# A change to a kernel

A Trainium2 kernel in raw Bass. Each change is traced through the code before it is run; then its result is given, and at the end why.

## The inputs

From the reference program:

~~~python
D_MODEL = 1024
BATCH = 1
SEQ = 512
DEPTH = 2
N_META = 16
NORM_EPS = 1e-6
SSM_D_INNER = 2 * D_MODEL
SSM_HEAD_DIM = 64
SSM_HEADS = SSM_D_INNER // SSM_HEAD_DIM
SSM_GROUPS = 4
SSM_HEADS_PER_GROUP = SSM_HEADS // SSM_GROUPS
SSM_STATE = 128
SSM_CONV = 4
SSM_CHUNK = 256
SSM_CONV_DIM = SSM_D_INNER + 2 * SSM_GROUPS * SSM_STATE
SSM_IN_DIM = SSM_D_INNER + SSM_CONV_DIM + SSM_HEADS
SB_HEAD_DIM = 64
SB_HEADS = D_MODEL // SB_HEAD_DIM
SB_WIDTH = SB_HEADS * SB_HEAD_DIM
SB_Q_BLOCK = 128
D_FF = 256 * ((8 * D_MODEL // 3 + 255) // 256)
FFN_CONV = 3
CHUNK = 64
LEFT_CHUNKS = 8
BAND = LEFT_CHUNKS + 1
ATTN_HEAD_DIM = 64
ATTN_HEADS = D_MODEL // ATTN_HEAD_DIM
MAX_REL = 256
DN_HEAD_DIM = 128
DN_HEADS = D_MODEL // DN_HEAD_DIM
DN_WIDTH = DN_HEADS * DN_HEAD_DIM
CONV_K = 4
D_FF_2 = 4 * D_MODEL
EPS = 1e-6
N_MIXERS = 2
N_ATTN_LAYERS = (DEPTH + 1) // 2
N_DN_LAYERS = DEPTH // 2
_drawn_inputs = setup_inputs
def setup_inputs(seed=0):
    out = dict(first_inputs(seed))
    for name, value in second_inputs(seed + 1).items():
        if name != "x":
            out[name + "_2"] = value
    return out
def setup_inputs(seed=0):
    import zlib
    import numpy as np
    out = dict(_drawn_inputs(seed))
    spreads = {}
    factors = {'kv_norm': 4.79,
     'sb_norm': 8.0,
     'ffn_norm': 2.884,
     'ffn_conv_b': 2.796,
     'attn_norm_2': 8.0,
     'attn_rel_bias_2': 4.111,
     'dn_norm_2': 3.619,
     'dn_head_norm_2': 6.276,
     'mlp_norm_2': 3.118,
     'final_norm_2': 2.872}
    for name, (base, spread) in spreads.items():
        noise = np.random.default_rng([zlib.crc32(name.encode()), seed]).standard_normal(out[name].shape)
        drawn = base * np.exp(spread * noise) if base else spread * noise
        out[name] = jnp.asarray(drawn.astype(out[name].dtype))
    for name, factor in factors.items():
        out[name] = (out[name] * factor).astype(out[name].dtype)
    return out
~~~

## The kernel

This version passes the check below. Parts that the changes do not touch are left out, as marked.

~~~python
from contextlib import ExitStack
import concourse.bass as bass
from concourse import mybir
F32 = mybir.dt.float32
F32R = mybir.dt.float32r
ACT = mybir.ActivationFunctionType
ALU = mybir.AluOpType
AX = mybir.AxisListType.X
P = 128
D = 1024
KT = D // P
META = 16
SEQ = 512
LA = META + SEQ
# ... lines 15 to 65 left out
LBLK = [(128 * i, min(P, LA - 128 * i), LA - 128 * i) for i in range(5)]
LOFF = [0, 528, 928, 1200, 1344]
LT_IN = SEQ + 4
LPK = 1360
LBANK = [[(0, 0, 0, 256), (1, 0, 256, 272)], [(2, 0, 128, 400)], [(3, 0, 256, 272)],
         [(3, 272, 384, 144)], [(3, 416, 512, 16)]]
SBANK = [[(0, 0, 0, 416), (1, 400, 416, 112)], [(1, 0, 128, 400)], [(2, 0, 256, 272)],
         [(2, 272, 384, 144)], [(2, 416, 512, 16)]]
def build_program(nc, slabs, params, x_in, rel_in, consts_in, out):
    ctx = ExitStack()
    with ctx:
        sems = {}
        def S(name):
            if name not in sems:
                sems[name] = ctx.enter_context(nc.semaphore(name))
            return sems[name]
# ... lines 82 to 94 left out
        xl, _ = place("x_lo", [P, KT, LA], F32R)
# ... lines 96 to 101 left out
        X, X0 = place("mix_x", [P, 16, LA])
        B, B0 = place("mix_b", [P, 5, D])
# ... lines 104 to 118 left out
        neg_ones = cst[:, P:2 * P]
        neg_tri = cst[:, 2 * P:3 * P]
# ... lines 121 to 129 left out
        ps = ctx.enter_context(nc.psum_tensor("ps", [P, 8, 512], F32))
# ... lines 131 to 141 left out
        def col(name, k=0, rows=slice(0, P)):
            return par[rows, PARAM_AT[name] + k:PARAM_AT[name] + k + 1]
# ... lines 144 to 180 left out
        def gemm(pe, name, hi, lo, T, blocks=KT, ready=None, between=None, norm=None):
            s0, t0, kgs = SLAB0[name], TILE0[name], KGS[name]
            def body(j, i):
                slot, kg = (s0 + j) % RING, j % kgs
                tslot = (t0 + j // kgs) % 2
                pe.wait_ge(S("w_lo"), s0 + j + 1 + 4 * i)
# ... lines 187 to 216 left out
        def blocks_pe(pe, s, bank, hi, lo, b0, b1, k0, start, stop, T=LA):
# ... lines 218 to 226 left out
        def gemm_lead(pe, name, hi, lo, k, ready, T):
            s0, t0 = SLAB0[name], TILE0[name]
            def part(j, b0, b1):
                for b in range(b0, b1):
                    if j == 0:
                        pe.wait_ge(ready[0], ready[1] + b + 1)
                    mm = blocks_pe(pe, s0 + j, 2 * ((t0 + j) % 2), hi, lo, b, b + 1, b, b == 0, b == k - 1, T)
                return mm
            for j in range(2):
                pe.wait_ge(S("w_lo"), s0 + j + 1)
# ... lines 237 to 240 left out
            for j in range(2, KT):
                pe.wait_ge(S("w_lo"), s0 + j + 1)
# ... lines 243 to 276 left out
        def residual_dve(dve, name, T, split=None, join=False):
            s0, kgs = SLAB0[name], KGS[name]
            def lows(u):
                for kg in range(kgs):
                    s = s0 + u * kgs + kg
                    if s + AHEAD < N_SLABS:
                        slab_lo(dve, s)
            for u in range(KT):
                if not join:
                    lows(u)
                dve.wait_ge(S("slab_done"), s0 + (u + 1) * kgs)
# ... lines 288 to 309 left out
        def residual_act(act, name, T, n=None, split=None, join=False, first=0):
            s0, kgs = SLAB0[name], KGS[name]
            for u in range(KT):
                for kg in range(kgs):
                    s = s0 + u * kgs + kg
                    if s >= s0 + first and s + AHEAD < N_SLABS:
# ... lines 316 to 549 left out
        later_r = take("later", P, dt=F32R)
        dt_in = take("dt_in", LA)
        ext = sb("ssdc_ext", SSM_HEADS, META, at=C0 + (LA + 2 * P) * 4)
# ... lines 553 to 563 left out
        cbx = take("cb_ext", GROUPS, META)
        cbc = take("cb_corner", GROUPS, META)
        into = sb("ssd_into", 2, LA - P, at=CST_AT + 4 * 4 * P)
        corner = sb("ssd_corner", SSM_HEADS, META, at=RVAR_AT)
# ... lines 568 to 575 left out
        CHUNK = ((0, P), (P, P), (2 * P, P), (3 * P, P + META))
        Y_BANK, E_BANK, PREP_BANK = 2, 6, 7
        CB, BT, X_T, U = 0, 1, 2, 7
# ... lines 579 to 585 left out
        def packed(i, t):
            return LOFF[i] + t - LBLK[i][0]
# ... lines 588 to 603 left out
        def ssd_pe(pe):
# ... lines 605 to 611 left out
            def rows_to_tokens():
                for g in range(GROUPS):
                    pe.matmul(ps[:, 6, 320 + META * g:336 + META * g], bc_t[:, g, 384:SEQ], bc_t[:, GROUPS + g, SEQ:LA],
                              start=True, stop=True)
                for g in range(GROUPS):
                    pe.matmul(ps[0:META, 6, 384 + META * g:400 + META * g], bc_t[:, g, SEQ:LA],
# ... lines 618 to 620 left out
                for i, (s0, n, _) in enumerate(LBLK):
                    pe.transpose(ps[0:n, 7, 32 * i:32 * i + 32], source_rows[:, s0:s0 + n], ident[R32, R32])
# ... lines 623 to 625 left out
            def bcast(hh):
                if hh >= 2:
                    pe.wait_ge(S("ssd_exp"), bc_no(hh - 2))
                b0, pick = bc_bank(hh), pick_r[:, hh:hh + 1].to_broadcast((P, P))
                pe.matmul(ps[:, b0, :], pick, a_two[:, 0:SEQ], start=True, stop=False, skip_group_check=True)
                mm = pe.matmul(ps[:, b0, :].rearrange("p (a t) -> p a t", a=4), sel_r[:],
                               later_r[:].rearrange("p (a t) -> p a t", a=1).to_broadcast((P, 4, P)),
                               start=False, stop=True, skip_group_check=True)
# ... lines 634 to 640 left out
            def prep(g, k):
# ... lines 642 to 644 left out
                if k == CB:
                    for s0, n, _ in LBLK[:4]:
                        mm = pe.matmul(ps[:, b, s0:s0 + P], bc_t[:, g, s0:s0 + P], bc_t[:, GROUPS + g, s0:s0 + P],
# ... lines 648 to 651 left out
                elif k < U:
                    s0, n, _ = LBLK[k - X_T]
                    for f in range(4):
                        mm = pe.transpose(ps[0:n, b, P * f:P * f + P], X[:, 4 * g + f, s0:s0 + n], ident[:])
# ... lines 656 to 660 left out
            def y_pair(p):
# ... lines 662 to 668 left out
                for i in range(4):
                    for po, d, hh in both:
                        pe.matmul(ps[po:po + 64, Y_BANK, P * i:P * i + P], x_tok[:, g % 2, i, d:d + 64],
                                  dec[:, hh % 4, P * i:P * i + P], start=True, stop=True, skip_group_check=True)
                for po, d, hh in both:
                    pe.matmul(ps[po:po + 64, Y_BANK + 1, 0:META], x_tok[:, g % 2, 3, d:d + 64], ext[:, hh, :],
                              start=True, stop=False, skip_group_check=True)
                for po, d, hh in both:
                    pe.matmul(ps[po:po + 64, Y_BANK + 1, 0:META], x_tok[0:META, g % 2, 4, d:d + 64], corner[0:META, hh, :],
                              start=False, stop=True, skip_group_check=True)
                if p % 4 == 0:
                    pe.wait_ge(S("ssd_prep_taken"), PREPS * (g + 1))
                for c in range(3):
                    t0, n = CHUNK[c + 1]
                    mm = pe.matmul(ps[:, Y_BANK + 1, META + t0 - P:META + t0 - P + n], st_t[:, g % 2, c, f:f + P],
                                   bc_t[:, GROUPS + g, t0:t0 + n], start=True, stop=True, skip_group_check=True)
# ... lines 685 to 756 left out
        def ssd_act(act):
# ... lines 758 to 769 left out
            conv_stage_act(act, "xs", 8, "ssd_conv_b", 32, LA, lambda k: tile_of(X, k, LA))
# ... lines 771 to 774 left out
            def factors():
# ... lines 776 to 778 left out
                v = corner[0:META, :, :]
# ... lines 780 to 788 left out
            def pick_pair(p):
                op = act.activation(pick2[:, p % 2, :].rearrange("p (a n) -> p a n", a=2),
                                    pick_r[:, 2 * p:2 * p + 2].rearrange("p (a o) -> p a o", o=1).to_broadcast((P, 2, 64)),
# ... lines 792 to 809 left out
            def group_hi(g, f):
                t = 4 * g + f
                act.wait_ge(S("hg_full"), t + 1)
                act.activation(hg_hi[:, t, :], X[:, t, :], ACT.Copy).then_inc(S("hg_hi"), 1)
            def take_prep(g, k):
# ... lines 815 to 820 left out
                elif k < U:
                    n = LBLK[k - X_T][1]
# ... lines 823 to 826 left out
            def square_y(g, f):
# ... lines 828 to 833 left out
                act.activation(sqb[:] if f else gsq[g % 2][:], X[:, t, :], ACT.Square).then_inc(S("ssd_gsq"), 1)
            for j in range(XT):
                if j:
                    slab_hi(act, Z0 + j)
                if j == 2:
# ... lines 839 to 841 left out
                    for rows, k in ((R32, 0), (R_LO, SSM_HEADS), (R_NONE, 0)):
                        act.activation(pick_r[rows, :], ident[rows, k:k + SSM_HEADS], ACT.Copy)
# ... lines 844 to 900 left out
        def ssd_dve(dve):
# ... lines 902 to 915 left out
            def decay_rows():
# ... lines 917 to 926 left out
                dve.tensor_scalar(a_two[R_NONE, :], ones[R_NONE, 0:1].to_broadcast((P - 2 * SSM_HEADS, LA)), 0.0, None,
# ... lines 928 to 934 left out
                dve.tensor_tensor(last_rows, head.rearrange("p (h o) -> p h o", o=1).to_broadcast((SSM_HEADS, SSM_HEADS, META)),
                                  a_rows[R32, SEQ:LA].rearrange("p (o t) -> p o t", o=1)
                                  .to_broadcast((SSM_HEADS, SSM_HEADS, META)), ALU.mult).then_inc(S("ssd_scan"), 1)
# ... lines 938 to 942 left out
            def tokens():
                dve.wait_ge(S("ssd_rows_t"), 1)
                dve.tensor_copy(a_tok[:, 0:4, :].rearrange("p a b -> p (a b)"), ps[:, 7, 0:128])
                dve.tensor_copy(a_tok[0:META, 4, :], ps[0:META, 7, 128:160]).then_inc(S("ssd_tok"), 1)
                dve.tensor_copy(cbx[:].rearrange("p g t -> p (g t)"), ps[:, 6, 320:384])
                dve.tensor_copy(cbc[0:META, :, :].rearrange("p g t -> p (g t)"), ps[0:META, 6, 384:448])
# ... lines 949 to 952 left out
                for t, n, i in ((ext, P, 3), (corner, META, 4)):
                    dve.tensor_tensor(t[0:n, :, :], ps[0:n, 5, :].rearrange("p (h t) -> p h t", h=SSM_HEADS),
                                      a_tok[0:n, i, :].rearrange("p (h o) -> p h o", o=1)
                                      .to_broadcast((n, SSM_HEADS, META)), ALU.subtract)
                dve.tensor_scalar(a_neg[:], a_tok[:, 0:4, :], -1.0, None, ALU.mult).then_inc(S("ssd_tok"), 1)
                dve.wait_ge(S("ssd_tok"), 2)
                dve.tensor_tensor(corner[0:META, :, :], corner[0:META, :, :],
                                  later_r[0:META, 0:META].bitcast(F32).rearrange("p (o t) -> p o t", o=1)
                                  .to_broadcast((META, SSM_HEADS, META)), ALU.add).then_inc(S("ssd_tok"), 1)
            def corners():
                dve.wait_ge(S("ssd_split"), 5)
                for t, cb, n in ((ext, cbx, P), (corner, cbc, META)):
                    for g in range(GROUPS):
                        v = t[0:n, HPG * g:HPG * g + HPG, :]
                        dve.tensor_tensor(v, v, cb[0:n, g, :].rearrange("p (o t) -> p o t", o=1)
                                          .to_broadcast((n, HPG, META)), ALU.mult)
            def carry(g, c):
# ... lines 970 to 972 left out
                dve.tensor_tensor(heads8(st_t[:, g % 2, c, :]), heads8(st_t[:, g % 2, c - 1, :]),
                                  e_tot[:, c - 1, HPG * g:HPG * g + HPG].rearrange("p (e o) -> p e o", o=1)
                                  .to_broadcast((P, HPG, 64)), ALU.mult).then_inc(S("ssd_carried"), 1)
# ... lines 976 to 985 left out
            def take_y(p):
# ... lines 987 to 990 left out
                dve.scalar_tensor_tensor(X[:, p, :], X[:, p, :], skip, y[:, 0:LA], ALU.mult, ALU.add)
                dve.tensor_tensor(into[:, p % 2, :], ps[:, Y_BANK + 1, META:META + LA - P], into[:, p % 2, :], ALU.mult)\
                   .then_inc(S("ssd_y_taken"), 1)
            def add_into(p):
                dve.wait_ge(S("ssd_y_taken"), p + 1)
                dve.tensor_tensor(X[:, p, P:LA], X[:, p, P:LA], into[:, p % 2, :], ALU.add).then_inc(S("ssd_gated"), 1)
            def gate_y(p):
# ... lines 998 to 1000 left out
                dve.tensor_tensor(X[:, p, :], X[:, p, :], z_t[:, p, :], ALU.mult).then_inc(S("ssd_gated"), 1)
            def group_full(g, f):
                t = 4 * g + f
                dve.wait_ge(S("ssd_grs"), g + 1)
                dve.scalar_tensor_tensor(X[:, t, :], X[:, t, :], col("ssd_gate_norm", t), rstd[:], ALU.mult,
                                         ALU.mult).then_inc(S("hg_full"), 1)
            def group_lo(g, f):
                t = 4 * g + f
                dve.wait_ge(S("hg_hi"), t + 1)
                dve.tensor_tensor(hg_lo[:, t, :], X[:, t, :], hg_hi[:, t, :].bitcast(F32),
# ... lines 1011 to 1085 left out
        def ssd_pool(pool):
# ... lines 1087 to 1094 left out
            def weigh(g, c):
# ... lines 1096 to 1100 left out
                pool.tensor_tensor(heads8(st_t[:, g % 2, c, :]), heads8(x_tok[:, g % 2, c, :]),
                                   w_tok[:, c, HPG * g:HPG * g + HPG].rearrange("p (e o) -> p e o", o=1)
                                   .to_broadcast((P, HPG, 64)), ALU.mult).then_inc(S("ssd_xw"), 1)
# ... lines 1104 to 1118 left out
        sp_t = take("softplus", 2, LPK)
        sw_t = take("weights", 2, LPK)
        sp_lo = sb("sb_softplus_lo", 2, LPK, dt=F32R, at=PAD_AT)
        sp_hi0 = sb("sb_softplus_hi0", LBLK[0][2], dt=F32R, at=SQB_AT)
        sp_hi1 = sb("sb_softplus_hi1", LOFF[4] - LOFF[1], dt=F32R, at=CST_AT + 4 * 4 * P)
        tri_r = sb("sb_tri", P, dt=F32R, at=SQA_AT + 4 * LBLK[1][2])
        SP_SPLIT = ((sp_hi1[:, LOFF[2] - LOFF[1]:LOFF[4] - LOFF[1]], LOFF[2], LOFF[4], 0),
                    (sp_hi1[:, 0:LOFF[2] - LOFF[1]], LOFF[1], LOFF[2], 1),
                    (sp_hi0[:, 416:LOFF[1]], 416, LOFF[1], 1),
                    (sp_hi0[:, 0:416], 0, 416, 2))
        run_t = {1: sb("sb_run1", LBLK[1][2], at=SQA_AT), 2: sb("sb_run2", LBLK[2][2], at=RVAR_AT),
                 3: sb("sb_run3", LBLK[3][2], at=RVAR_AT + 4 * LBLK[2][2])}
        q_swap = sb("sb_q_swap", LA - P, at=CST_AT + 4 * 12 * P)
        o_hi = sb("o_hi", KT, LA, dt=F32R, at=X0)
        o_lo = sb("o_lo", KT, LA, dt=F32R, at=X0 + KT * LA * 4)
        SB_PARTS = [((4, 3, 2), ((4, 2, 416, 512, 16), (3, 2, 272, 384, 144), (2, 2, 0, 256, 272)),
                     ((P, 2, 0, LOFF[2], 416), (META, 2, 416, LOFF[4], 16)),
                     ((P, LOFF[2], LOFF[4]), (META, LOFF[4], LPK))),
                    ((1,), ((1, 1, 0, 128, 400), (0, 1, 400, 416, 112)),
                     ((P, 1, 0, LOFF[1], 400), (P, 1, 400, 416, 112)), ((P, 416, LOFF[2]),)),
                    ((0,), ((0, 0, 0, 0, 416),), ((P, 0, 0, 0, 416),), ((P, 0, 416),))]
        NH = 16
        SV, TV0 = SLAB0["vq"], TILE0["vq"]
        def sb_base(hh):
            return 2 + 3 * (hh % 2)
        def k_swap(f):
            c = P * ((f + 4) % KT)
            return B[:, 0:2, c:c + P]
        def v_tile(f):
            return TV0 + 3 * f
        def q_tile(f):
            return TV0 + 3 * f + (1 if f < 2 else 2)
        def vt_tile(f):
            return TV0 + 3 * f + (2 if f < 2 else 1)
        def vt_bank(f):
            return 0 if f else 4
        V_BANK, Q_BANK = (2, 6), (0, 0)
        O_PIECES = ((0, 0, 0, 256), (1, 0, 256, 272))
        def sb_pe(pe):
            gemm(pe, "k", xh, xl, LA, ready=(S("x_lo"), 16), norm=2)
            def v_half(f, half, bank):
                s = SV + 2 * f
                if half == 0:
                    pe.wait_ge(S("w_lo"), s + 1)
                    if f == 0:
                        pe.wait_ge(S("tile_taken"), v_tile(0) + 1)
                    elif f > 1:
                        pe.wait_ge(S("tile_taken"), 2 + v_tile(f))
                mm = blocks_pe(pe, s, bank, xh, xl, 4 * half, 4 * half + 4, 4 * half, half == 0, half == 1)
                if half:
                    mm.then_inc(S("slab_done"), 1)
            def q_half(f, half, bank):
                s = SV + 2 * f + 1
                if half == 0:
                    pe.wait_ge(S("w_lo"), s + 1)
                    if f == 0:
                        pe.wait_ge(S("tile_taken"), q_tile(0) + 1)
                    else:
                        pe.wait_ge(S("tile_taken"), 2 + q_tile(f))
                    pe.wait_ge(S("x_lo"), 32)
                mm = blocks_pe(pe, s, bank, mh, ml, 4 * half, 4 * half + 4, 4 * half, half == 0, half == 1)
                if half:
                    mm.then_inc(S("slab_done"), 1)
            def v_transposes(f):
                pe.wait_ge(S("tile_taken"), 2 + v_tile(f) + 1)
                for i, (s0, n, _) in enumerate(LBLK):
                    mm = pe.transpose(ps[0:n, vt_bank(f) + i // 4, P * (i % 4):P * (i % 4) + P], X[:, 15, s0:s0 + n], ident[:])
                mm.then_inc(S("sb_vt"), 1)
            def logits(hh):
                f, po, b0 = hh // 2, 64 * (hh % 2), sb_base(hh)
                pe.wait_ge(S("tile_taken"), 2 + (vt_tile(0) if hh == 0 else v_tile(1) if hh == 1 else q_tile(f)) + 1)
                if hh >= 2:
                    pe.wait_ge(S("sb_o"), hh - 1)
                if hh % 2 == 0:
                    pe.wait_ge(S("swapped"), 64 * (f + 1))
                own, other = slice(po, po + 64), slice(64 - po, P - po)
                def block(i, piece, start):
                    s0, n, _ = LBLK[i]
                    bk, c, t, m = SBANK[i][piece]
                    if i in (1, 2):
# ... lines 1199 to 1205 stand in the diff
                block(0, 0, True)
                pe.wait_ge(S("sb_block4"), hh + 1)
                block(2, 0, False).then_inc(S("sb_logits"), 1)
                pe.wait_ge(S("block1"), hh + 1)
                block(0, 1, False).then_inc(S("sb_logits"), 1)
            def subtract_sums(hh):
                b0 = sb_base(hh)
                for k, (_, pieces, _, _) in enumerate(SB_PARTS):
                    pe.wait_ge(S("sb_masked"), 3 * hh + k + 1)
# ... lines 1215 to 1235 stand in the diff
                po, b0 = 64 * (hh % 2), sb_base(hh)
                pe.wait_ge(S("sb_min"), 3 * hh + 3)
# ... lines 1238 to 1249 stand in the diff
                s, t = SLAB0[f"sb_out{r}"] + u // 2, TILE0[f"sb_out{r}"] + u
                if u % 2 == 0:
                    pe.wait_ge(S("w_lo"), s + 1)
                pe.wait_ge(S("tile_taken"), t + (2 if all_taken else 1))
                mm = blocks_pe(pe, s, bank, o_hi[:, :, LA - LT_IN:LA], o_lo[:, :, LA - LT_IN:LA], 4 * (u % 2), 4 * (u % 2) + 4,
                               4 * r, True, True, LT_IN)
                mm.then_inc(S("slab_done") if u % 2 else S("sb_even"), 1)
            def filler(hh, half):
                if hh < 12:
                    (q_half if hh % 2 else v_half)(hh // 2 + 2, half, 0)
                else:
                    out_tile(0, 2 * (hh - 12) + half, 0, True)
            for half in range(2):
                v_half(0, half, V_BANK[0])
            for half in range(2):
                q_half(0, half, Q_BANK[0])
            v_transposes(0)
            for half in range(2):
                v_half(1, half, V_BANK[1])
            logits(0)
            for half in range(2):
                q_half(1, half, Q_BANK[1])
            logits(1)
            pe.wait_ge(S("tile_taken"), 2 + q_tile(1) + 1)
            v_transposes(1)
            pe.wait_ge(S("sb_tri"), 1)
            for hh in range(NH):
                subtract_sums(hh)
                filler(hh, 0)
                values(hh)
                filler(hh, 1)
                if hh + 2 < NH:
                    logits(hh + 2)
                if hh < 12 and hh % 2 == 0:
                    v_transposes(hh // 2 + 2)
            pe.wait_ge(S("sb_o"), NH)
            for u in range(KT):
                out_tile(1, u, 2 * ((TILE0["sb_out1"] + u) % 2), u == 0)
        def sb_act(act):
            stats_act(act, 2, LA)
            for j in range(KT):
                slab_hi(act, SLAB0["k"] + j)
                if j == 0:
                    act.wait_ge(S("slab_done"), SLAB0["k"])
                sem, v = after_residual(2, j)
                act.wait_ge(sem, v)
                act.activation(mh[:, j, :], h[:, j, :], ACT.Copy, scale=col("sb_norm", j)).then_inc(S("x_hi"), 1)
            for j in range(4):
                slab_hi(act, SV + j)
            act.preload_act_table_set("natural_log_exp_and_others")
            def softplus_parts(hh):
                b0, w = sb_base(hh), sw_t[:, hh % 2, :]
                act.wait_ge(S("sb_logits"), 2 * hh + 2)
                if hh >= 2:
                    act.wait_ge(S("sb_values"), hh - 1)
                for _, _, spans, _ in SB_PARTS:
                    for n, bk, c, o, m in spans:
                        op = act.activation(w[0:n, o:o + m], ps[0:n, b0 + bk, c:c + m], ACT.Abs)
                op.then_inc(S("sb_abs"), 1)
                act.wait_ge(S("sb_abs"), hh + 1)
                act.activation(w[:, 0:LOFF[4]], w[:, 0:LOFF[4]], ACT.Exp, scale=-1.0)
                act.activation(w[0:META, LOFF[4]:LPK], w[0:META, LOFF[4]:LPK], ACT.Exp, scale=-1.0).then_inc(S("sb_e"), 1)
                act.wait_ge(S("sb_e"), hh + 1)
                for _, _, _, parts in SB_PARTS:
                    for n, o, e in parts:
                        op = act.activation(w[0:n, o:e], w[0:n, o:e], ACT.Ln, bias=1.0)
                    op.then_inc(S("sb_ln"), 1)
            def weights(hh):
                w = sw_t[:, hh % 2, :]
                for k, (_, _, _, parts) in enumerate(SB_PARTS):
                    act.wait_ge(S("sb_min"), 3 * hh + k + 1)
                    for n, o, e in parts:
                        op = act.activation(w[0:n, o:e], w[0:n, o:e], ACT.Exp)
                    op.then_inc(S("sb_exp"), 1)
            def softplus_hi(hh):
                if hh:
                    act.wait_ge(S("sb_sums"), 3 * hh)
                for k in range(3):
                    act.wait_ge(S("sb_masked"), 3 * hh + k + 1)
                    for high, o, e, part in SP_SPLIT:
                        if part == k:
                            op = act.activation(high, sp_t[:, hh % 2, o:e], ACT.Copy)
                    op.then_inc(S("sb_sp_hi"), 1)
            def out_hi(hh):
                po, b0 = 64 * (hh % 2), sb_base(hh)
                act.wait_ge(S("sb_values"), hh + 1)
                for bk, c, l0, m in O_PIECES:
# ... lines 1337 to 1342 stand in the diff
                if hh + 1 < NH:
                    softplus_parts(hh + 1)
                weights(hh)
                slab_hi(act, SV + 4 + hh)
                out_hi(hh)
                if hh + 1 < NH:
                    softplus_hi(hh + 1)
            for u in range(KT):
                if u % 2 == 0:
                    slab_hi(act, SLAB0["sb_out1"] + u // 2)
                split_hi(act, 3, 4, u, "ffn_norm", LT_IN, KT)
                square(act, 3, u, LT_IN)
        def sb_dve(dve):
            stats_dve(dve, 2)
            for j in range(KT):
                slab_lo(dve, SLAB0["k"] + j)
                take_scaled(dve, "k", j, 0, X[:, j, :], LA)
                dve.wait_ge(S("x_hi"), KT * 3 + j + 1)
                dve.scalar_tensor_tensor(ml[:, j, :], h[:, j, :], col("sb_norm", j), mh[:, j, :].bitcast(F32),
                                         ALU.mult, ALU.subtract).then_inc(S("x_lo"), 1)
            def take_v(f, bank):
                dve.wait_ge(S("slab_done"), SV + 2 * f + 1)
                dve.tensor_tensor(cut(X[:, 15, :], LA), ps[:, bank:bank + 2, 0:264], cut(rstd[:], LA), ALU.mult)\
                   .then_inc(S("tile_taken"), 1)
            def take_q(f, bank):
                dve.wait_ge(S("slab_done"), SV + 2 * f + 2)
                dve.scalar_tensor_tensor(cut(X[:, 8 + f, :], LA), ps[:, bank:bank + 2, 0:264], 0.125, cut(rstd[:], LA),
                                         ALU.mult, ALU.mult).then_inc(S("tile_taken"), 1)
            def take_vt(f):
                b = vt_bank(f)
                dve.wait_ge(S("sb_vt"), f + 1)
                dve.tensor_copy(B[:, 0:4, P * f:P * f + P], ps[:, b, :].rearrange("p (a n) -> p a n", a=4))
                dve.tensor_copy(B[0:META, 4, P * f:P * f + P], ps[0:META, b + 1, 0:P]).then_inc(S("tile_taken"), 1)
            def softplus_sum(hh):
                b0, w, s = sb_base(hh), sw_t[:, hh % 2, :], sp_t[:, hh % 2, :]
                if hh >= 2:
                    dve.wait_ge(S("sb_sums"), 3 * (hh - 1))
                for k, (_, _, spans, _) in enumerate(SB_PARTS):
                    dve.wait_ge(S("sb_ln"), 3 * hh + k + 1)
                    for n, bk, c, o, m in spans:
                        op = dve.scalar_tensor_tensor(s[0:n, o:o + m], ps[0:n, b0 + bk, c:c + m], 0.0, w[0:n, o:o + m],
                                                      ALU.max, ALU.add)
                    op.then_inc(S("sb_softplus"), 1)
            def log_weights(hh):
                b0, w = sb_base(hh), sw_t[:, hh % 2, :]
                for k, (_, _, spans, _) in enumerate(SB_PARTS):
                    dve.wait_ge(S("sb_sums"), 3 * hh + k + 1)
                    for n, bk, c, o, m in spans:
                        op = dve.tensor_scalar(w[0:n, o:o + m], ps[0:n, b0 + bk, c:c + m], 0.0, None, ALU.min)
                    op.then_inc(S("sb_min"), 1)
            def softplus_lo(hh):
                for k in range(3):
                    dve.wait_ge(S("sb_sp_hi"), 3 * hh + k + 1)
                    if k < 2:
                        dve.wait_ge(S("sb_run"), 3 * hh + 2 + k)
                    for high, o, e, part in SP_SPLIT:
                        if part == k:
                            op = dve.tensor_tensor(sp_lo[:, hh % 2, o:e], sp_t[:, hh % 2, o:e], high.bitcast(F32), ALU.subtract)
                    op.then_inc(S("sb_sp_lo"), 1)
            def out_lo(hh):
                po, b0 = 64 * (hh % 2), sb_base(hh)
                dve.wait_ge(S("sb_o_hi"), hh + 1)
                for bk, c, l0, m in O_PIECES:
                    op = dve.tensor_tensor(o_lo[po:po + 64, hh // 2, l0:l0 + m], ps[po:po + 64, b0 + bk, c:c + m],
                                           o_hi[po:po + 64, hh // 2, l0:l0 + m].bitcast(F32), ALU.subtract)
                op.then_inc(S("sb_o"), 1)
            def add_out(r, u, bank):
                s, t = SLAB0[f"sb_out{r}"] + u // 2, TILE0[f"sb_out{r}"] + u
                if u % 2:
                    dve.wait_ge(S("slab_done"), s + 1)
                else:
                    dve.wait_ge(S("sb_even"), 4 * r + u // 2 + 1)
# ... lines 1415 to 1429 stand in the diff
            take_vt(1)
            for hh in range(NH):
                log_weights(hh)
                if hh + 1 < NH:
                    softplus_sum(hh + 1)
                slab_lo(dve, SV + 4 + hh)
                if hh >= 12:
                    add_out(0, 2 * (hh - 12), 0)
                out_lo(hh)
                if hh + 1 < NH:
                    softplus_lo(hh + 1)
                if hh >= 12:
                    add_out(0, 2 * (hh - 12) + 1, 0)
                elif hh % 2:
                    take_q(hh // 2 + 2, 0)
                else:
                    take_v(hh // 2 + 2, 0)
                    take_vt(hh // 2 + 2)
            for u in range(KT):
                if u % 2 == 0:
                    slab_lo(dve, SLAB0["sb_out1"] + u // 2)
                add_out(1, u, 2 * ((TILE0["sb_out1"] + u) % 2))
                if u >= 1:
                    split_lo(dve, 4, u - 1, "ffn_norm", LT_IN, KT)
            split_lo(dve, 4, KT - 1, "ffn_norm", LT_IN, KT)
        def sb_pool(pool):
            def keep_earlier(t, hh, ready, sem):
                for k, (blocks, _, _, _) in enumerate(SB_PARTS):
                    pool.wait_ge(ready, 3 * hh + k + 1)
                    for i in blocks:
                        n = LBLK[i][1]
                        v = t[0:n, hh % 2, LOFF[i]:LOFF[i] + n]
                        op = pool.affine_select(out=v, in_=v, compare_op=ALU.is_gt, fill=0.0, base=0,
                                                pattern=[[1, n]], channel_multiplier=-1)
                    op.then_inc(sem, 1)
            def running_sums(hh):
                if hh:
                    pool.wait_ge(S("sb_sums"), 3 * hh)
                for k, (blocks, _, _, _) in enumerate(SB_PARTS):
                    pool.wait_ge(S("sb_softplus"), 3 * hh + k + 1)
                    for i in blocks:
                        n, nl = LBLK[i][1:]
                        v = sp_t[0:n, hh % 2, LOFF[i]:LOFF[i] + n]
                        op = pool.affine_select(out=v, in_=v, compare_op=ALU.is_gt, fill=0.0, base=0,
                                                pattern=[[1, n]], channel_multiplier=-1)
                    op.then_inc(S("sb_masked"), 1)
                    for i in blocks:
                        if i in run_t:
                            n, nl = LBLK[i][1:]
                            own, sums = sp_t[:, hh % 2, LOFF[i]:LOFF[i] + nl], run_t[i]
                            earlier = sp_t[:, hh % 2, LOFF[4]:LPK] if i == 3 else run_t[i + 1][:]
                            pool.wait_ge(S("sb_masked"), 3 * hh + k + 1)
                            if i < 3:
                                pool.wait_ge(S("sb_run"), 3 * hh + 3 - i)
                            pool.tensor_copy(sums[:, 0:P], own[:, 0:P])
                            pool.tensor_tensor(sums[:, P:nl], own[:, P:nl], earlier, ALU.add).then_inc(S("sb_run"), 1)
            running_sums(0)
            for hh in range(NH):
                keep_earlier(sw_t, hh, S("sb_exp"), S("sb_w"))
                if hh + 1 < NH:
                    running_sums(hh + 1)
            stats_pool(pool, 3, LT_IN)
        def join_pe(pe):
            pe.wait_ge(S("sumsq"), 7 * 5)
            pe.matmul(ps[:, 4, :], ones[:, 0:P], sqa[:, 0:SEQ], start=True, stop=True)
            pe.wait_ge(S("join_sum"), KT - 1)
            pe.matmul(ps[:, 5, :], ones[:, 0:P], t1[:, 0, 0:SEQ], start=True, stop=True).then_inc(S("stat_ready"), 1)
        def join_dve(dve):
            v = rvar[:, 0:SEQ]
            dve.wait_ge(S("stat_ready"), 5)
            dve.tensor_scalar(v, ps[:, 4, :], EPS / D, EPS * EPS, ALU.mult, ALU.add).then_inc(S("join_var"), 1)
            dve.wait_ge(S("join_var"), 1)
            dve.scalar_tensor_tensor(v, ps[:, 5, :], 1.0 / D, v, ALU.mult, ALU.add).then_inc(S("join_var"), 1)
            stats_dve(dve, 4)
        def join_act(act):
            v = rvar[:, 0:SEQ]
            act.preload_act_table_set("natural_log_exp_and_others")
            act.wait_ge(S("join_var"), 2)
# ... lines 1508 to 1531 left out
        T_AT = [(3, 0), (4, 0), (5, 0), (4, 384)]
# ... lines 1533 to 1547 left out
        def rel_pe(pe):
# ... lines 1549 to 1563 left out
            def scores(hh):
                f, po = hh // 2, 64 * (hh % 2)
# ... lines 1566 to 1570 left out
                own, other = slice(po, po + 64), slice(64 - po, P - po)
                def block(i):
                    n, (bk, c) = P * (i + 1), S_AT[i]
                    if i in (1, 2):
                        q, k = rel_q[other, P * (i - 1):P * i], rel_k[other, 0:n]
                    else:
                        q, k = X[own, f, P * i:P * i + P], X[own, 8 + f, 0:n]
                    return pe.matmul(ps[:, bk, c:c + n], q, k, start=True, stop=True, skip_group_check=True)
# ... lines 1579 to 1583 left out
            def transposes(hh):
# ... lines 1585 to 1589 left out
                for j in range(4):
                    bk, c = T_AT[j]
                    for i in range(j, 4):
                        mm = pe.transpose(ps[:, bk, c + P * (i - j):c + P * (i - j + 1)],
                                          prob[:, hh % 2, POFF[i] + P * j:POFF[i] + P * j + P], ident[:])
                mm.then_inc(S("rel_t"), 1)
            def values(p):
# ... lines 1597 to 1602 left out
                for j in range(4):
                    n = SEQ - P * j
                    for z in range(2):
                        hh = 2 * p + z
                        mm = pe.matmul(ps[64 * z:64 * z + 64, O_BANK, P * j:SEQ], B[:, j, 64 * hh:64 * hh + 64],
                                       probT[:, z, TOFF[j]:TOFF[j] + n], start=j == 0, stop=j == 3, skip_group_check=True)
# ... lines 1609 to 1690 left out
        def rel_dve(dve):
            slab_lo(dve, SR)
            join_dve(dve)
            def take_unit(n):
# ... lines 1695 to 1697 left out
                if kind == 0:
                    op = dve.tensor_tensor(X[:, 8 + f, 0:SEQ], src, rstd[:, 0:SEQ], ALU.mult)
                elif kind == 1:
                    op = dve.scalar_tensor_tensor(X[:, f, 0:SEQ], src, 0.125, rstd[:, 0:SEQ], ALU.mult, ALU.mult)
# ... lines 1702 to 1706 left out
            def take_vt(f):
                dve.wait_ge(S("rel_vt"), f + 1)
                dve.tensor_copy(B[:, 0:4, P * f:P * f + P], ps[:, 3, :].rearrange("p (a n) -> p a n", a=4))\
                   .then_inc(S("rel_vt_taken"), 1)
            def maxima(hh):
# ... lines 1712 to 1714 left out
                for i in S_ORDER:
                    n, (bk, c) = P * (i + 1), S_AT[i]
# ... lines 1717 to 1720 left out
                    dve.tensor_tensor_reduce(prob[:, hh % 2, POFF[i]:POFF[i] + n], ps[:, bk, c:c + n],
# ... lines 1722 to 1734 left out
            def take_t(hh):
# ... lines 1736 to 1738 left out
                for j in range(1, 4):
                    n, (bk, c) = SEQ - P * j, T_AT[j]
                    op = dve.tensor_copy(probT[:, hh % 2, TOFF[j]:TOFF[j] + n], ps[:, bk, c:c + n])
# ... lines 1742 to 1838 left out
        def l2_square(act, u):
# ... lines 1840 to 1842 left out
            act.activation(l2_buf[u], X[:, l2_tile(u), 0:SEQ], ACT.Square).then_inc(S("l2_sq"), 1)
        row_buf = [zd_t[R8, 3 + k, 0:SEQ] for k in range(5)]
        ab_t, g_rows = sqb, rvar
        def kc(hh, c):
            return X[:, 8 + hh, P * c:P * c + P]
        HALF_P = P // 2
        DN_TOP, DN_LOW = slice(0, HALF_P), slice(HALF_P, P)
# ... lines 1850 to 1852 left out
        def dn_packed(t, q, rows=slice(0, P)):
            return t[rows, DN_CP * q:DN_CP * q + DN_CP, 0:HALF_P]
        def dn_packed_bank(bank, q, rows=slice(0, P)):
            return ps[rows, bank, HALF_P * DN_CP * q:HALF_P * DN_CP * (q + 1)].rearrange("p (a b) -> p a b", b=HALF_P)
# ... lines 1857 to 1859 left out
        def dn_over_chunks(m):
            return m.rearrange("p (o n) -> p o n", o=1).to_broadcast((P, CH, HALF_P))
        def dn_pe(pe):
# ... lines 1863 to 1869 left out
            def after_z(j):
# ... lines 1871 to 1890 left out
                elif j == 6:
                    pe.wait_ge(S("dn_tok"), 2)
                    pe.wait_ge(S("l2_done"), 8)
                    to_tokens(lambda f: X[:, 8 + f, :], 0, *K_BANKS[0])
                elif j == 7:
                    pe.wait_ge(S("l2_ln"), 16)
                    for i in (1, 3, 2):
                        if i == 3:
                            pe.wait_ge(S("k_tokens"), 1)
                        to_tokens(lambda f: X[:, 8 + f, :], i, *K_BANKS[i])
# ... lines 1901 to 1910 left out
            for pr in range(DH // 2):
                both = [(z, 2 * pr + z, 4 * z, buf[z]) for z in range(2)]
                for z, hh, b0, w in both:
# ... lines 1914 to 1917 left out
                    pe.matmul(ps[:, b0, :], ident[R8, hh:hh + 1].to_broadcast((DH, P)), g_rows[R8, 0:SEQ],
                              start=True, stop=True)
                    pe.matmul(ps[:, b0 + 1, :], ident[RB, 32 + hh:33 + hh].to_broadcast((DH, P)), ab_t[RB, 0:SEQ],
                              start=True, stop=True).then_inc(S("dn_bc"), 1)
                for z, hh, b0, w in both:
# ... lines 1923 to 1928 left out
                    for c in range(CH):
                        mm = pe.matmul(ps[:, b0 + 3, P * c:P * c + P], kc(hh, c), X[:, hh, P * c:P * c + P],
                                       start=True, stop=True)
                    mm.then_inc(S("dn_kk"), 1)
                def dn_turn(bank, c, a):
                    for r in (DN_TOP, DN_LOW):
                        mm = pe.matmul(ps[r, bank, HALF_P * c:HALF_P * c + HALF_P], a[r, c, 0:HALF_P], ident[r, r],
                                       start=True, stop=True, skip_group_check=True)
                    return mm
                def dn_block(bank, c, a, b):
                    for r in (DN_TOP, DN_LOW):
                        mm = pe.matmul(ps[r, bank, HALF_P * c:HALF_P * c + HALF_P], a[r, c, 0:HALF_P], b[r, c, 0:HALF_P],
                                       start=True, stop=True, skip_group_check=True)
# ... lines 1942 to 1975 left out
                for z, hh, b0, w in both:
                    for q in range(DN_PARTS):
                        pe.wait_ge(S("dn_xm"), 24 * pr + 20 + 2 * z + DN_STEP * (q + 1))
                        for c in range(DN_CP * q, DN_CP * q + DN_CP):
                            mm = pe.matmul(ps[DN_LOW, b0 + 2 * q, HALF_P * c:HALF_P * c + HALF_P], w[LT][DN_TOP, c, HALF_P:P], w[XM][DN_TOP, c, 0:HALF_P],
                                           start=True, stop=True, skip_group_check=True)
                        mm.then_inc(S("dn_pw"), DN_STEP)
                for z, hh, b0, w in both:
                    for q in range(DN_PARTS):
                        pe.wait_ge(S("dn_w"), 24 * pr + 20 + 2 * z + DN_STEP * (q + 1))
                        for c in range(DN_CP * q, DN_CP * q + DN_CP):
                            mm = pe.matmul(ps[DN_TOP, b0 + 1 + 2 * q, HALF_P * c:HALF_P * c + HALF_P], w[DM][DN_LOW, c, 0:HALF_P], w[XTM][DN_LOW, c, 0:HALF_P],
                                           start=True, stop=True, skip_group_check=True)
                        mm.then_inc(S("dn_px"), DN_STEP)
                for c in range(CH):
# ... lines 1991 to 1996 left out
                    for z, hh, b0, w in both:
# ... lines 1998 to 2003 left out
                        pe.matmul(ps[:, b0 + 1, 0:P], w[XTM][DN_TOP, c, :], src[DN_TOP, :], start=True, stop=False, skip_group_check=True)
                        pe.matmul(ps[DN_LOW, b0 + 1, 0:P], w[XTM][DN_LOW, c, 0:HALF_P], src[DN_LOW, :],
                                  start=False, stop=True, skip_group_check=True).then_inc(S("dn_vp"), 1)
# ... lines 2007 to 2018 left out
        def dn_act(act):
# ... lines 2020 to 2022 left out
            conv_stage_act(act, "dn_qk", 24, None, CONV0["dn_in"], SEQ, lambda k: tile_of(X, k, SEQ))
# ... lines 2024 to 2082 left out
            for pr in range(DH // 2):
# ... lines 2084 to 2104 left out
                for k in range(1, 7):
                    for z, hh, b0, w in both:
                        if k == 1:
                            act.wait_ge(S("dn_pm"), hh + 1)
                        rows = DN_LOW if k == 6 else slice(0, P)
                        for q in range(DN_PARTS):
                            act.wait_ge(S("dn_pw"), 28 * pr + 4 * k + 2 * z + DN_STEP * (q + 1))
                            act.activation(dn_packed(w[DM], q, rows), dn_packed_bank(b0 + 2 * q, q, rows), ACT.Copy)\
                               .then_inc(S("dn_w"), DN_STEP)
                    z = k % 2
                    if k in (2, 3):
                        for c in range(CH):
                            op = act.activation(buf[z][BV][:, c, :], B[:, c, P * (2 * pr + z):P * (2 * pr + z) + P], ACT.Copy,
# ... lines 2118 to 2134 left out
        def dn_dve(dve):
# ... lines 2136 to 2158 left out
            def l2_apply(g):
                for u in range(4 * g, 4 * g + 4):
                    t = l2_tile(u)
                    dve.wait_ge(S("l2_r"), u + 1)
                    dve.scalar_tensor_tensor(X[:, t, 0:SEQ], X[:, t, 0:SEQ], P ** -0.5 if t < 8 else 1.0,
# ... lines 2164 to 2169 left out
            for j in range(KT):
# ... lines 2171 to 2176 left out
                if 1 <= j <= 4:
                    take_tokens(B, j - 1, j - 1, 1, 2)
# ... lines 2179 to 2211 left out
            for pr in range(DH // 2):
                both = [(z, 2 * pr + z, 4 * z, buf[z]) for z in range(2)]
                for z, hh, b0, w in both:
                    dve.wait_ge(S("dn_bc"), hh + 1)
                    dve.tensor_tensor(w[KB][:].rearrange("p a b -> p (a b)"), X[:, 8 + hh, 0:SEQ], ps[:, b0 + 1, :],
# ... lines 2217 to 2242 left out
                def queries(z, hh, b0, w):
                    dve.wait_ge(S("dn_egc"), hh + 1)
                    q = w[QG][:].rearrange("p a b -> p (a b)")
                    dve.tensor_tensor(q, q, X[:, hh, 0:SEQ], ALU.mult)
# ... lines 2247 to 2293 left out
        def dn_pool(pool):
# ... lines 2295 to 2302 left out
            for u in range(N_EARLY, 16):
                if u >= NL2:
                    pool.wait_ge(S("l2_done"), u - NL2 + 1)
                pool.tensor_tensor(l2_buf[u % NL2], X[:, l2_tile(u), 0:SEQ], X[:, l2_tile(u), 0:SEQ], ALU.mult)\
# ... lines 2307 to 2358 left out
        def _(sp):
# ... lines 2360 to 2380 left out
            def swap_sb(f):
# ... lines 2382 to 2384 left out
                swap_halves(k_swap(f), X[:, f, P:3 * P].rearrange("p (a n) -> p a n", a=2), S("swapped"))
                swap_halves(q_swap[:], X[:, 8 + f, P:LA], S("swapped"))
            def swap_rel(f):
# ... lines 2388 to 2390 left out
                swap_halves(rel_k[:], X[:, 8 + f, 0:3 * P], S("swapped"))
                swap_halves(rel_q[:], X[:, f, P:3 * P], S("swapped"))
# ... lines 2393 to 2421 left out
        def _(pool):
# ... lines 2423 to 2425 left out
        def _(act):
# ... lines 2427 to 2433 left out
        def _(dve):
# ... lines 2435 to 2445 left out
        def _(pe):
# ... lines 2447 to 2462 left out
def host_arrays(np, a):
# ... lines 2464 to 2509 left out
    params = np.concatenate([values[n] for n, _ in PARAM_COLS], axis=1)
# ... lines 2511 to 2516 left out
    one = np.ones((P, P))
# ... lines 2518 to 2536 left out
~~~

## The check

Each version is built for the chip and then run in the instruction-level simulator with its race detector on. The run must end, and the outputs must be finite and agree with the reference within bounds. A version can fail by a data race, a semaphore race, a deadlock, NaN or inf, wrong values, a read of memory that it has not written, or a refusal by the build. The simulator fills memory that was never written with NaN and refuses most reads of bytes that still belong to an earlier tile. The race detector takes semaphore waits and drains, with what follows from them, as order. Queue order serves between TensorE's matmuls and transposes, except in the row-tile case below; on another engine it does not order a compute instruction's write after an earlier compute instruction's read, whatever the distance. It also counts as data races, when nothing orders them, two engines on one PSUM bank and 32-partition quadrant, reads included; two matmuls from different row tiles of one tiling mode into one bank and quadrant; and two Pool instructions in which different Q7 cores both read or both write the same 16 partitions, the cores being counted from each operand's start partition. A wait on an engine's compute instruction covers its earlier compute instructions. Most reads of SBUF or PSUM bytes last written under another tensor's name are refused, padding included.

## Change 1, to the kernel above

~~~diff
--- before.py
+++ after.py
@@ -1199,7 +1199,9 @@
                         k, q = k_swap(f)[other, i - 1, :], q_swap[other, t - P:t - P + m]
                     else:
                         k, q = X[own, f, s0:s0 + n], X[own, 8 + f, t:t + m]
-                    return pe.matmul(ps[0:n, b0 + bk, c:c + m], k, q, start=start, stop=True, skip_group_check=True)
+                    if i == 4:
+                        k = k.rearrange("p (a n) -> p a n", a=1).to_broadcast((64, P // META, META))
+                    return pe.matmul(ps[:, b0 + bk, c:c + m], k, q, start=start, stop=True, skip_group_check=True)
                 block(3, 0, True)
                 block(1, 0, True).then_inc(S("block1"), 1)
                 block(4, 0, False).then_inc(S("sb_block4"), 1)
@@ -1215,21 +1217,20 @@
                     pe.wait_ge(S("sb_run"), 3 * hh + (2 if k == 0 else 3))
                     pe.wait_ge(S("sb_sp_lo"), 3 * hh + k + 1)
                     for i, bk, c, t, m in pieces:
-                        n = LBLK[i][1]
                         p = packed(i, t)
                         if i == 4:
-                            mm = pe.matmul(ps[0:n, b0 + bk, c:c + m], neg_tri[0:n, 0:n], sp_t[0:n, hh % 2, p:p + m],
+                            mm = pe.matmul(ps[:, b0 + bk, c:c + m], neg_tri, sp_t[:, hh % 2, p:p + m],
                                            start=False, stop=True, skip_group_check=True)
                         else:
                             high = sp_hi1[:, p - LOFF[1]:p - LOFF[1] + m] if i else sp_hi0[:, p:p + m]
                             for v in (high, sp_lo[:, hh % 2, p:p + m]):
-                                mm = pe.matmul(ps[0:n, b0 + bk, c:c + m], tri_r[:], v,
+                                mm = pe.matmul(ps[:, b0 + bk, c:c + m], tri_r[:], v,
                                                start=False, stop=True, skip_group_check=True)
                         if i < 4:
-                            sj, nj, _ = LBLK[i + 1]
+                            sj = LBLK[i + 1][0]
                             a = max(t, sj)
-                            later = run_t[i + 1][:, a - sj:t + m - sj] if i < 3 else sp_t[0:nj, hh % 2, packed(4, a):LPK]
-                            mm = pe.matmul(ps[0:n, b0 + bk, c + a - t:c + m], neg_ones[0:nj, 0:n], later,
+                            later = run_t[i + 1][:, a - sj:t + m - sj] if i < 3 else sp_t[:, hh % 2, packed(4, a):LPK]
+                            mm = pe.matmul(ps[:, b0 + bk, c + a - t:c + m], neg_ones, later,
                                            start=False, stop=True, skip_group_check=True)
                     mm.then_inc(S("sb_sums"), 1)
             def values(hh):
@@ -1238,12 +1239,12 @@
                 for k, (blocks, _, _, _) in enumerate(SB_PARTS):
                     pe.wait_ge(S("sb_w"), 3 * hh + k + 1)
                     for i in blocks:
-                        s0, n, _ = LBLK[i]
+                        s0 = LBLK[i][0]
                         for bk, c, l0, m in O_PIECES:
                             t = max(l0, s0)
                             if t < l0 + m:
-                                mm = pe.matmul(ps[po:po + 64, b0 + bk, c + t - l0:c + m], B[0:n, i, 64 * hh:64 * hh + 64],
-                                               sw_t[0:n, hh % 2, packed(i, t):packed(i, t) + l0 + m - t],
+                                mm = pe.matmul(ps[po:po + 64, b0 + bk, c + t - l0:c + m], B[:, i, 64 * hh:64 * hh + 64],
+                                               sw_t[:, hh % 2, packed(i, t):packed(i, t) + l0 + m - t],
                                                start=(bk, i) in ((1, 4), (0, 1)), stop=i == 0, skip_group_check=True)
                 mm.then_inc(S("sb_values"), 1)
             def out_tile(r, u, bank, all_taken):
@@ -1337,6 +1338,7 @@
                     op = act.activation(o_hi[po:po + 64, hh // 2, l0:l0 + m], ps[po:po + 64, b0 + bk, c:c + m], ACT.Copy)
                 op.then_inc(S("sb_o_hi"), 1)
             act.activation(tri_r[:], neg_tri, ACT.Copy).then_inc(S("sb_tri"), 1)
+            act.wait_ge(S("sb_zero"), 1)
             softplus_parts(0)
             softplus_hi(0)
             for hh in range(NH):
@@ -1415,15 +1417,17 @@
                 dve.tensor_tensor(cut(hv(u, LT_IN), LT_IN), ps[:, bank:bank + 2, 0:LT_IN // 2], cut(hv(u, LT_IN), LT_IN),
                                   ALU.add).then_inc(S("tile_taken"), 1)
             slab_lo(dve, SV)
+            for rows in (sp_t[:, :, LOFF[4]:LPK], sw_t[:, :, LOFF[4]:LPK], B[:, 4, :]):
+                op = dve.memset(rows, 0.0)
+            op.then_inc(S("sb_zero"), 1)
             slab_lo(dve, SV + 1)
             take_v(0, V_BANK[0])
             slab_lo(dve, SV + 2)
             take_q(0, Q_BANK[0])
+            dve.wait_ge(S("sb_zero"), 1)
             take_vt(0)
-            dve.memset(sp_t[:, :, LOFF[4]:LPK], 0.0).then_inc(S("sb_zero"), 1)
             slab_lo(dve, SV + 3)
             take_v(1, V_BANK[1])
-            dve.wait_ge(S("sb_zero"), 1)
             softplus_sum(0)
             take_q(1, Q_BANK[1])
             softplus_lo(0)
~~~

### Trace

1. Hunks in order.
 - (a) `logits.block`: for `i == 4`, `k` becomes a (64, 8, 16) broadcast. Every block writes `ps[:, b0 + bk, c:c + m]`.
 - (b) `subtract_sums`: the `0:n` and `0:nj` slices go, so block 4 uses full `neg_tri` and block 3 full `neg_ones`, each with all rows of `sp_t`'s tail.
 - (c) `values`: all rows of `B[:, i, ...]` and `sw_t`.
 - (d) `sb_act`: a wait `sb_zero >= 1` before `softplus_parts(0)`.
 - (e) `sb_dve`: three memsets (tails of `sp_t` and `sw_t`, and `B[:, 4, :]`) after `slab_lo(dve, SV)`. The `sb_zero` wait moves ahead of `take_vt(0)`.

2. Hunk (a), shape. `LBLK[4]` is (512, 16, 16) and `SBANK[4]` is (2, 416, 512, 16). `k = X[own, f, 512:528]` is 64 x 16. The rearrange with a=1 and `to_broadcast((64, P // META, META))` gives 64 x 8 x 16, which is 128 stationary columns. The output is 128 x 16 and the moving operand 64 x 16. Output row r gets the logit of key r mod 16, so rows 0..15 are what they were. The other blocks have n = 128, so they do not change. Is a stationary operand with a zero-step free dimension legal? `bcast` already uses `pick_r[...].to_broadcast((P, P))` there, but with one free dimension. The Trainium skill says an operand is a start address with step and count pairs, partitions from dim 0 and later dims as steps along the partition, which this form fits. Whether the builder counts the columns of a two-dimensional stationary operand as a product is not printed; that stays a small doubt.

3. Hunk (a), bits and banks. Bank b0+2 receives block 3 (start, cols 272:416), block 4 (416:432) and block 2 (0:272). Does block 4 meet stale bits in rows 16..127? Block 3 writes all four quadrants with start=True, and by the Trainium skill's PSUM page that clears the whole 2 KiB bank in each of them. Block 4 with start=False therefore overwrites on all 128 rows. Nothing is left over from the previous head.

4. Hunk (a), row tiles. Blocks 3 and 4 both read `own`; block 2 reads `other`. Block 4 now covers quadrants 1..3 as well. `block(4, 0, False).then_inc(S("sb_block4"), 1)` is followed by `pe.wait_ge(S("sb_block4"), hh + 1)` before `block(2, ...)`, so the different row tiles do not overlap; that wait covers block 3 also. Block 1 is in bank b0+1, and `block(0, 1)` there waits on `block1`. Previous users: head 0 takes banks 2..4, and the transposes of `v_transposes(0)` used 4 and 5. `logits(0)` waits for `tile_taken` past `vt_tile(0)`. Head 1 takes 5..7 after `v_tile(1)`; later heads wait `sb_o >= hh - 1`, and blocks 3 already wrote all these quadrants behind those waits.

5. Hunk (b), values. For i=4, p = 1344 + 512 - 512 = 1344, so `sp_t[:, hh % 2, 1344:1360]`, K = 128. Rows 16..127 hold the memset zero if nothing else writes them. Writers of the tail: `softplus_sum` with `(META, 2, 416, LOFF[4], 16)` touches rows 0..15, and the Pool select has n = 16. So the extra contraction terms are 0 times constants. Rows 0..15 use `neg_tri[0:16, 0:16]` as before. Rows 16..127 of the output get finite values on cols 416:432. Who reads them? The P-row span for part 0 is `(P, 2, 0, LOFF[2], 416)`, stopping at col 416, and the 416 span has META rows. They are unread.

6. Hunk (b), other operands. For i=3: t=384, sj=512, a=512, cols 272+128=400 to 416, `later` = tail 1344:1360, 16 columns, with zero rows adding nothing. For i<3, nj was already 128. `neg_tri` and `neg_ones` are cst columns 128..384, while `sp_hi1` begins at column 16*P/4 = 4P of cst, so they remain intact.

7. Hunk (c). For i=4 only the piece (1, 0, 256, 272) qualifies: t=512, output cols 256:272, `sw_t[:, hh % 2, 1344:1360]`, `B[:, 4, 64*hh:64*hh+64]`. Does NaN enter through a 0 x NaN product? Rows 16..127 of both are memset: `B[:, 4, :]` covers all 1024 columns, and `sw_t[:, :, LOFF[4]:LPK]` covers both slots. ACT's full-row Exp stops at `LOFF[4]`; every tail write (Abs, Exp, Ln, min, select) has 16 rows. `take_vt` writes `B[0:META, 4, ...]`. `k_swap` writes `B[:, 0:2, ...]`, never index 4. Both factors remain zero. The start flag still falls on (1, 4), first in its bank.

8. Ordering of the memsets forward. DVE: `dve.wait_ge(S("sb_zero"), 1)` precedes `take_vt(0)`, so its overlapping write to `B[0:16, 4, 0:128]` is ordered, and `softplus_sum(0)` too. ACT: the new wait precedes its first write of `sw_t`. The increment sits on the last of three memsets, and a wait covers the earlier ones. PE: `logits(0)` waits for the `tile_taken` of `take_vt(0)`, issued after the DVE wait, so every PE read of the three regions is ordered. Pool reads `sp_t[:, hh % 2, LOFF[4]:LPK]` on 128 rows behind `sb_softplus`, which comes after the wait. `sb_zero` has one increment and two waits for 1, so no ambiguous count arises.

9. Ordering backward. The memsets move before `take_v(0)`, and `sw_t` and `B[:, 4, :]` gain rows. Could an earlier phase still read those bytes? Before them DVE has run eight `take_scaled(dve, "k", ...)`, which need the k gemm and the norm, and has waited `x_hi` to KT*3 + 8. PE's SSD matmuls precede the k gemm on its queue, and ACT's SSD work precedes the `mh` copies. Pool's SSD products were consumed by PE before the residual that feeds the norm. The DVE's own SSD reads lead through increments to those same PE instructions. The bodies of `take_scaled` and the allocation lines are left out, so the addresses of `mh`, `ml` and other live tensors cannot be compared. The printed sb overlays sit at PAD, SQB, CST, SQA and RVAR, and X0 for `o_hi`, not at B0.

10. Deadlock. The memsets need `slab_lo(dve, SV)`; ACT issues `slab_hi` for SV..SV+3 before its new wait. PE's v_half(0) needs the slab low part, also before the memsets. ACT's wait needs only DVE progress that asks nothing later of ACT. No cycle appears.

11. Engine rules. The memsets are fp32 to SBUF. The new PE operands are fp32 in SBUF with K = 128 and at most 128 stationary columns; outputs lie within one bank (432 <= 512). `values` keeps its 64-row column tile. No space is added.

12. Weighing. The riskiest new accesses are the all-row reads of `B[:, 4, ...]` and `sw_t`'s tail, closed by `for rows in (sp_t[...], sw_t[...], B[:, 4, :])` and the `sb_zero` wait before `take_vt(0)`. What remains is the builder's treatment of the two-dimensional broadcast stationary operand and unseen addresses. The forecast is a pass.

Verdict before the run: it passes the check (chance of passing: 82 in 100).

### Result

The version was refused by the build.

~~~text
AssertionError: matmul: the stationary operand (lhsT) lowers to [[8448, 64], [0, 8], [1, 16]], which must be a [K, M] pattern with exactly one free dimension (got 3 dims including the partition dim); slice or rearrange lhsT so its free dims merge (the compiler back end: "RHS AP can only have one free dimension")
  line 2452, in _: part(pe)
  line 1270, in sb_pe: logits(0)
  line 1207, in logits: block(4, 0, False).then_inc(S("sb_block4"), 1)
  line 1204, in block: return pe.matmul(ps[:, b0 + bk, c:c + m], k, q, start=start, stop=True, skip_group_check=True)
~~~

## Trying a fix

The build refuses the stationary operand of block 4. In [[8448, 64], [0, 8], [1, 16]], 8448 is the partition step of `X` (16 tiles of `LA` = 528), 64 the rows of `own`, and the other two pairs are the 8 repeats and the 16 keys. The step of 0 cannot merge with the step of 1, so two free dimensions remain where one is allowed. The added rearrange and `to_broadcast` in `block` set this off; trace step 2 left it as a doubt. `bcast` repeats one column and so keeps one free dimension. No single pattern repeats sixteen keys. A repair needs a legal block 4 and finite values in rows 16..127 of columns 416:432 before the full-row sums. A zero product over all 128 rows, before block 4, supplies both.

~~~diff
--- before.py
+++ after.py
@@ -1201,6 +1201,7 @@
                         k, q = X[own, f, s0:s0 + n], X[own, 8 + f, t:t + m]
                     if i == 4:
-                        k = k.rearrange("p (a n) -> p a n", a=1).to_broadcast((64, P // META, META))
-                    return pe.matmul(ps[:, b0 + bk, c:c + m], k, q, start=start, stop=True, skip_group_check=True)
+                        pe.matmul(ps[:, b0 + bk, c:c + m], X[own, f, s0 - P:s0], ident[own, 64 - po:64 - po + m],
+                                  start=False, stop=True, skip_group_check=True)
+                    return pe.matmul(ps[0:n, b0 + bk, c:c + m], k, q, start=start, stop=True, skip_group_check=True)
                 block(3, 0, True)
                 block(1, 0, True).then_inc(S("block1"), 1)
~~~

`ident[own, 64 - po:64 - po + m]` lies off the diagonal, so the product is zero. Block 3 has cleared the bank's bits, so zeros fill all 128 rows of columns 416:432, and block 4 adds its logits to rows 0..15. Both stationary operands have one free dimension and both matmuls use the row tile of `own`. No count or space changes. The remaining risk is in the memsets: a left-out tensor live at their bytes, or an unordered earlier reader. Chance of passing: 80 in 100.

The patched version passed the check.

The run confirms that the refusal is gone and that the remaining hunks pass together; none was tested alone, and the patched version was not run on a chip. The patch cures the fault. It gives up block 4 as one full-row matmul: rows 16..127 hold zeros, from one more matmul per head. "A repair needs" finite values there first is too strong: in rows 32..127, whose bits block 3 cleared, the `neg_tri` product overwrites. The printed spans of ACT and DVE read only rows 0..15 of those columns.

## Why change 1 failed

The rule comes from the message, which quotes the compiler back end: without a `perf_mode` such as DoubleRow, a matmul's stationary operand must lower to `[K, M]` with exactly one free dimension, after the free dims that can merge have merged. Before the change, block 4 took `X[own, f, s0:s0 + n]`, a contiguous run of 16 columns, and wrote the matching `ps[0:n, ...]`; that plain slice kept it within the rule.

On a chip. The build refuses this version, so no program exists and nothing reaches a chip.

The trace in hindsight. Step 2 met the deciding operand and judged it wrongly. It took the page's start address with step and count pairs as enough ("which this form fits"), but that general layout does not show that a stationary operand may use several free dimensions. It left only "a small doubt" over how columns are counted, and step 11 then checked the dtype, the memory, K and "at most 128 stationary columns", not the number of free dimensions. Step 11's "K = 128" is also false for this operand: it has 64 rows, as step 2 itself says. That slip plays no part in the refusal. Step 9's list of printed `sb` overlays is also incomplete, since `ext` is placed at an offset from `C0`; this plays no part either.

The printed code gave a warning. In `bcast` the broadcast weights `pick_r[:, hh:hh + 1].to_broadcast((P, P))` have one free dimension, and the 4 x P broadcast of `later_r` is the moving operand. That contrast suggests the limit without proving it.

The bank, zero-fill and ordering findings of steps 3 to 10 do not bear on this refusal, and the build stopped before the failing version could test them. The patched version passed with hunks (b) to (e) in place, but its block 4 is not the one that steps 3 and 4 describe.

To carry over. When a change reshapes or broadcasts a matmul's stationary operand, write out its lowered step and count pairs and check that the free dimensions merge into one. A similar pattern accepted as the moving operand is no evidence for the stationary one.
